# A change to a kernel

A Trainium2 kernel in raw Bass. Each change is traced through the code before it is run; then its result is given, and at the end why.

## The inputs

From the reference program:

~~~python
D_MODEL = 1024
BATCH = 1
SEQ = 256
DEPTH = 1
DEC_BATCH = 8
DEC_SEQ = 4
PAST_LEN = 256
PAGE_SIZE = 128
N_HEADS = 8
HEAD_DIM = D_MODEL // N_HEADS
N_KV_HEADS = 2
GROUP = N_HEADS // N_KV_HEADS
N_IDX_HEADS = 8
IDX_DIM = 64
TOPK_MAX = 256
Q_BLOCK = 128
D_CONV = D_MODEL
CONV_WIDTH = 31
N_SUBKEYS = 128
N_EXPERTS = N_SUBKEYS * N_SUBKEYS
PEER_HEADS = 8
PEER_KEY_DIM = 256
PEER_HALF = PEER_KEY_DIM // 2
PEER_TOPK = 16
PEER_CHUNK = 256
N_ADA = 6
EPS = 1e-6
NEG_INF = -1e30
SPLITS = (N_HEADS * HEAD_DIM, N_KV_HEADS * HEAD_DIM, N_KV_HEADS * HEAD_DIM,
          N_IDX_HEADS * IDX_DIM, IDX_DIM, N_IDX_HEADS, 2 * D_CONV, 2 * D_MODEL)
D_IN = sum(SPLITS)
F32 = jnp.float32
kernel_name = 'dsa_conformer_peer_adaln_decode_step'
~~~

The reference program's inputs, by name, type and shape:

~~~text
x_prompt: float32 [1, 256, 1024]
x_sample: float32 [8, 4, 1024]
cache_k: float32 [20, 128, 2, 128]
cache_v: float32 [20, 128, 2, 128]
cache_idx_k: float32 [20, 128, 64]
state_conv: float32 [8, 30, 1024]
page_table: int32 [8, 2]
c_prompt: float32 [1, 1024]
c_sample: float32 [8, 1024]
w_ada: float32 [1024, 6144]
b_ada: float32 [6144]
g_norm1: float32 [1024]
g_norm2: float32 [1024]
w_in: float32 [1024, 6216]
g_q: float32 [128]
g_k: float32 [128]
w_o_attn: float32 [1024, 1024]
w_dw: float32 [31, 1024]
b_dw: float32 [1024]
ln_g: float32 [1024]
ln_b: float32 [1024]
w_conv_out: float32 [1024, 1024]
w_out: float32 [1024, 1024]
w_q_peer: float32 [1024, 2048]
sub_keys1: float32 [128, 128]
sub_keys2: float32 [128, 128]
u_emb: float32 [16384, 1024]
v_emb: float32 [16384, 1024]
~~~

## The kernel

This version passes the check below. Parts that the changes do not touch are left out, as marked.

~~~python
from contextlib import ExitStack
import numpy as np
import concourse.bass as bass
from concourse import mybir
P = 128
D = 1024
KC = D // P
TP, NSEQ, TD = 256, 8, 4
TS = NSEQ * TD
T = TP + TS
NQ = TP // P
NT = NQ + 1
NG = 1 + NSEQ
H, KV = 8, 2
HG = H // KV
IH, ID = 8, 64
CW = 31
LEFT = CW - 1
PAGE, NPAGES = 128, 2
PAST = PAGE * NPAGES
PROMPT_TOPK = TP // 4
SAMPLE_TOPK = (PAST + TD) // 4
NSUB, PH, PTOP = 128, 8, 16
# ... lines 24 to 26 left out
R = 4
# ... lines 28 to 30 left out
CG = ADA_COLS // P
# ... lines 32 to 43 left out
for key in LINEAR:
# ... lines 45 to 48 left out
CW_ADA = 32
def spread(keys, start, each, every=1):
    out, n = [], start
    for i, key in enumerate(keys):
# ... lines 53 to 74 left out
POS = {("ada", g, s): i * R + s for i, g in enumerate(FIRST) for s in range(R)}
LOADS = [g * R + s for g in FIRST for s in range(R)]
for key in PLAN:
    if key[0] not in ("v", "turn"):
# ... lines 79 to 83 left out
MIXED = TP // 4
BEFORE = 32
# ... lines 86 to 101 left out
for key in BANKED:
    if key[0] in ("ki", "qi", "v", "gate_a", "gate_b", "turn", "peer_q"):
        n_evac += 1
        ACT_EVAC[key] = n_evac
    if key[0] in ("k", "q"):
# ... lines 107 to 109 left out
CUT = [key for key in PLAN if any(key[0] in kinds for kinds in STAGES) and key not in (("conv_a", 0), ("conv_g", 0))]
# ... lines 111 to 123 left out
def build(nc, a):
# ... lines 125 to 127 left out
    with ExitStack() as ctx:
        def sb(name, *shape, dt=f32):
            return ctx.enter_context(nc.sbuf_tensor(name, [P] + list(shape), dt))
        def sem(name):
            return ctx.enter_context(nc.semaphore(name))
# ... lines 133 to 140 left out
        with ExitStack() as before_gates:
            def sb_early(name, *shape, dt=f32):
                return before_gates.enter_context(nc.sbuf_tensor(name, [P] + list(shape), dt))
# ... lines 144 to 208 left out
        rz.at = z_at
# ... lines 210 to 225 left out
        r1.at = m_at
        s_prT = r1.take(NPAGES + 1, NSEQ * H * TD)
# ... lines 228 to 242 left out
        windows = xn[:, :, :].rearrange("p k t -> p (k t)")[:, 0:KC * NSEQ * (CW + 1)]\
            .rearrange("p (k b j) -> p k b j", b=NSEQ, j=CW + 1)
        ri = Region(big, i_at + NSEQ * NPAGES * PAGE)
        ri.at = i_at
# ... lines 247 to 251 left out
        assert late.at == KC * T
# ... lines 253 to 267 left out
        assert late.at <= NSUB * TP
        tail = Region(big, NBIG)
        tail.at = NSUB * TP
# ... lines 271 to 275 left out
        NHOT = 4
        parts = sb("parts", 4, TP)
        act = sb("act", 2, T)
        gate2 = sb("gate2", KC, NG)
        hot1 = sb("hot1", NHOT, 2, P, dt=f32r)
        hot2 = sb("hot2", NHOT, P, dt=f32r)
        act_bs = [parts[:, :, :], act_odd]
        pick_at = sb("pick_at", 3, TS, dt=u32)
# ... lines 284 to 295 stand in the diff
        x_dram = nc.dram_tensor("x_dram", [P, KC, T], f32, kind="Internal").ap()
        ps = [ctx.enter_context(nc.psum_tensor(f"ps{b}", [P, 512], f32)) for b in range(8)]
        lin, adab, stb, pa = ps[0:NBANK], ps[2], ps[3], ps[4:8]
        iota_ps = ps[7][:, 0:P]
# ... lines 300 to 314 left out
        u_done = sem("u_done")
        bank_done = sem("bank_done")
        o_done = sem("o_done")
        hi_ready = sem("hi_ready")
        lo_ready = sem("lo_ready")
# ... lines 320 to 322 left out
        s_picked = sem("s_picked")
        s_weighted = sem("s_weighted")
        row_in = [sem(f"row_in{s}") for s in range(NROW)]
        row_zero = sem("row_zero")
# ... lines 327 to 332 stand in the diff
        rhs_hi = sem("rhs_hi")
        rhs_lo = sem("rhs_lo")
        s_attn_hi = sem("s_attn_hi")
        s_attn_lo = sem("s_attn_lo")
# ... lines 337 to 342 left out
        w_hi = sem("w_hi")
# ... lines 344 to 434 left out
        gelued = sem("gelued")
        weighted = sem("weighted")
        y_out = sem("y_out")
        stored = sem("stored")
# ... lines 439 to 443 left out
        def _(sp):
            def load(n, slot):
                sp.dma_start(ring[:, slot, :], a["stream"][n]).then_inc(tile_loaded[slot], 16)
            def load_page(n):
                page = sp.value_load(pages[0:1, n:n + 1], min_val=0, max_val=a["cache_k"].shape[0] - 1)
                for dst, src in ((cache_i[0:ID, n], "cache_i"), (cache_i[ID:P, n], "cache_i"),
                                 (cache_k[:, n].rearrange("p v n -> p (v n)"), "cache_k"), (cache_v[:, n], "cache_v")):
                    sp.dma_start(dst, a[src][bass.ds(page, 1)].rearrange("o p n -> (o p) n")).then_inc(cache_in, 16)
            for n, at in enumerate(LOADS):
                if n < NWIDE:
                    sp.dma_start(wide_tiles[:, n], a["stream"][at]).then_inc(wide_loaded[n], 16)
                    continue
                if n >= NWIDE + R:
                    sp.wait_ge(tile_done, n - R + 1)
                load(at, n % R)
                if n in PAGE_AT:
                    sp.wait_ge(pages_in, 16)
                    load_page(PAGE_AT.index(n))
                late = n - POS["attn_out", 2]
                if 0 <= late < 2 * R:
                    sp.wait_ge(s_mixed, 1)
                    sp.dma_start(late_tiles[:, late], a["stream"][LATE[late]]).then_inc(late_loaded[late], 16)
                if n == POS["conv_out", 0]:
                    sp.wait_ge(qk_ready, len(QK))
                    sp.wait_ge(act_evac, ACT_EVAC["v", NT - 1])
                    sp.dma_start(a["kT"], kT).then_inc(stored, 16)
                    sp.dma_start(a["v_prompt"], vtok[:, 0:NQ, 0:KV * P]).then_inc(stored, 16)
                    sp.dma_start(a["v_sample"], vtok[0:TS, NQ, 0:KV * P]).then_inc(stored, 16)
                    sp.dma_start(a["kiT"], ki[0:ID]).then_inc(stored, 16)
            for c in range(R):
                sp.wait_ge(tile_done, NRING + c - R + 1)
                load(NLIN + c, slot_of(c))
            def load_expert(c, n):
                sp.wait_ge(hi_ready, c + 1)
                sp.wait_ge(lo_ready, c + 1)
                sp.dma_start(ring[:, slot_of(n), :],
                             a["stream"][bass.ds(c + (NLIN + R), 1)].rearrange("o p n -> (o p) n"))\
                    .then_inc(tile_loaded[slot_of(n)], 16)
            def u_turn(g):
                for n in range(R):
                    load_expert(g * R + n, n)
                    sp.wait_ge(gelued, g * R + (n + 1))
                    sp.dma_start(act_dram[:, bass.ds(g * R + n, 1), :].rearrange("p o t -> p (o t)"), act[:, n % 2, 0:TP])\
                        .then_inc(act_stored[n % 2], 16)
                    sp.dma_start(s_act_rows[bass.ds(g * R + n, 1)].rearrange("o p t -> (o p) t"), act[:, n % 2, TP:T])\
                        .then_inc(act_stored[n % 2], 16)
            with sp.Fori(0, NSUB // R - 2) as g:
                u_turn(g)
            sp.wait_ge(gate_copied, 2 * MIXED)
            for s in range(2):
                sp.wait_ge(act_stored[s], 32 * (NSUB // 2 - R))
            for b in range(2):
                sp.dma_start(act_bs[b], act_dram[:, b * R:(b + 1) * R, :]).then_inc(act_loaded[b], 16)
            with sp.Fori(NSUB // R - 2, NSUB // R) as g:
                u_turn(g)
            for s in range(2):
                sp.wait_ge(act_stored[s], 32 * NSUB // 2)
            def v_turn(g, b):
                sp.wait_ge(w_lo, g * R)
                sp.dma_start(act_bs[b], act_dram[:, bass.ds(g * R + R, R), :]).then_inc(act_loaded[b], 16)
# ... lines 504 to 507 left out
            with sp.Fori(0, 5) as g2:
                v_turn(g2 * 2 + 1, 0)
                v_turn(g2 * 2 + 2, 1)
            sp.dma_start(xe, x_dram).then_inc(x_loaded, 16)
# ... lines 512 to 523 stand in the diff
            nc.gpsimd.memset(cs, 0.0).then_inc(zeroed, 1)
            nc.gpsimd.memset(ones[:, :], 1.0).then_inc(zeroed, 1)
            nc.gpsimd.memset(eps, EPS).then_inc(zeroed, 1)
            nc.gpsimd.memset(zp[:, :, 0:LEFT], 0.0).then_inc(zeroed, 1)
# ... lines 528 to 540 left out
            def low_tiles(kinds):
                for n, key in enumerate(CUT):
# ... lines 543 to 572 left out
            pool.wait_ge(lin_lo, CUT.index(("attn_out", 0)))
# ... lines 574 to 576 left out
            pool.wait_ge(stored, 16 * 4)
            for n in range(2):
                pool.dma_start(sk[:, n], a["sub_keys"][n]).then_inc(peer_in, 16)
            low_tiles(("peer_q",))
# ... lines 581 to 587 left out
            for n in range(R):
                cut_low(n, n, *((u_done, n - 1) if n >= 2 else (tile_done, NRING)) if n else (tile_done, NRING - 1))
            with pool.Fori(1, NSUB // R) as g:
                for n in range(R):
                    cut_low(g * R + n, n, u_done, g * R + (n - 1))
# ... lines 593 to 601 left out
            pool.wait_ge(gate_copied, 2 * MIXED)
# ... lines 603 to 608 left out
            for j in range(TS):
                if j == 2:
                    pool.wait_ge(weighted, 18 + D // TP)
                if j >= NROW:
                    pool.wait_ge(row_summed, j - NROW + 1)
# ... lines 614 to 619 stand in the diff
                eng.wait_ge(*ready)
                nc.scalar.activation(xn[:, :, :], src[:, :, :], ACT.Square).then_inc(squares, 1)
            def root(value):
                eng.wait_ge(stats, value)
                nc.scalar.activation(rstd, stb[:, 0:T], ACT.Sqrt, bias=eps, scale=1.0 / D).then_inc(stat_r, 1)
# ... lines 625 to 630 left out
            nc.scalar.activation(cs[:, :, 0:NG], cT, ACT.Sigmoid).then_inc(c_sig, 1)
# ... lines 632 to 634 left out
            for i in range(NFIRST):
                eng.wait_ge(tile_done, (i + 1) * R)
                nc.scalar.activation(m_row[:, i], lin[i % 2][:, 0:P], ACT.Copy).then_inc(ada_copied, 1)
# ... lines 638 to 641 left out
            def group_copy(g):
# ... lines 643 to 645 left out
                nc.scalar.activation(m_row2[:, g % 2], adab[:, 0:P], ACT.Copy).then_inc(ada_copied, 1)
            def turned_copy(g):
                key = ("turn", g)
                eng.wait_ge(group_turned, g - NFIRST + 1)
                nc.scalar.activation(mod[:, g // 2, g % 2 * CG:(g % 2 + 1) * CG],
                                     lin[BANK[key]][:, 0:P].rearrange("p (c g) -> p c g", g=CW_ADA)[:, :, 0:NG],
                                     ACT.Copy).then_inc(act_evac, 1)
            def evac(key, dst, func=ACT.Copy):
                eng.wait_ge(tile_done, POS[key] + 1)
                nc.scalar.activation(dst, lin[BANK[key]][:, 0:T], func).then_inc(act_evac, 1)
            def cut_tile(key):
                n, at = CUT.index(key), POS[key]
                eng.wait_ge(tile_loaded[at % R], loaded(at))
# ... lines 659 to 661 left out
                nc.scalar.activation(split[:, n % 2, 0], ring[:, at % R, :], ACT.Copy).then_inc(lin_hi, 1)
            def cut_rhs(parts, src, k, ready, value, n=T):
                eng.wait_ge(ready, value)
                nc.scalar.activation(parts[:, 0, k * T:k * T + n], src[:, k, 0:n], ACT.Copy).then_inc(rhs_hi, 1)
# ... lines 666 to 668 left out
            for key in HEAD:
                kind, m = key[:2]
                if kind not in ("v", "turn", "ada"):
                    at = POS[key] + 1
                    while at in ADA_AT:
                        at += 1
                    if at in KEY_AT:
                        cut_tile(KEY_AT[at])
# ... lines 677 to 683 left out
                elif kind == "conv_g":
                    eng.wait_ge(tile_done, POS[key] + 1)
                    nc.scalar.activation(sig[:, m], lin[BANK[key]][:, 0:T], ACT.Sigmoid).then_inc(sig_ready, 1)
                    if m == 3:
                        eng.wait_ge(conv_in, 32)
                        nc.scalar.activation(zs[:, :, :, 0:LEFT], staged_s, ACT.Copy).then_inc(state_in, 1)
# ... lines 690 to 698 left out
                else:
# ... lines 700 to 702 left out
                    if key == ("q", 3):
                        eng.wait_ge(z_ready, 2 * KC)
                        nc.scalar.activation(staged_s, zs[:, :, :, TD:TD + LEFT], ACT.Copy).then_inc(conv_staged, 1)
                        nc.scalar.activation(staged_p, zp[:, :, TP:TP + LEFT], ACT.Copy).then_inc(conv_staged, 1)
# ... lines 707 to 735 left out
            for par in range(2):
                cols = slice(par * 128, par * 128 + 128)
                nc.scalar.activation(s_relu[:, :, cols], pa[par][:, 0:256].rearrange("p (m b) -> p m b", m=NPAGES),
                                     ACT.Relu, scale=IDX_SCALE).then_inc(s_relued, 1)
# ... lines 740 to 742 left out
            for n in range(KC):
                cut_tile(CUT[NHEAD + KC + n + 1])
                if n == 0:
                    for k in range(KC):
                        eng.wait_ge(y_normed, k + 1)
                        nc.scalar.activation(y[:, k], y[:, k], ACT.Silu, bias=cvec[:, 2, k:k + 1],
                                             scale=cvec[:, 1, k:k + 1]).then_inc(conv_ready, 1)
# ... lines 750 to 754 left out
            for n in range(NQ * H + 2):
# ... lines 756 to 768 left out
                if 1 <= n <= NQ * H:
# ... lines 770 to 774 left out
                    nc.scalar.activation(prT[:, m % 2, 0:keys], pa[2][:, 0:keys], ACT.Copy).then_inc(turned_copied, 1)
# ... lines 776 to 782 left out
                if n == 13:
                    eng.wait_ge(s_mixed_copied, 4)
                    nc.scalar.activation(hi_all[:, :, TP:T], attn[:, :, TP:T], ACT.Copy).then_inc(s_attn_hi, 1)
# ... lines 786 to 807 left out
            cut_tile(("peer_q", 0))
            eng.wait_ge(tile_done, POS["out", KC - 1] + 1)
            eng.wait_ge(h2_ready, 1)
            nc.scalar.activation(hi_all[:, :, TP:T], h2[:, :, TP:T], ACT.Copy).then_inc(s_rhs_hi, 1)
# ... lines 812 to 815 left out
            def cut_high(c, n, loaded, first=False):
                eng.wait_ge(tile_loaded[slot_of(n)], loaded)
                if not first:
                    eng.wait_ge(hi_used, c - 1)
                    eng.wait_ge(lo_ready, c - 1)
                nc.scalar.activation(split[:, (n + ODD) % 2, 0], ring[:, slot_of(n), :], ACT.Copy).then_inc(hi_ready, 1)
            def first_of(n):
                return 16 * (loads_before(n) + 1)
            eng.wait_ge(stored, 16 * 4)
            for n in range(2 * PH):
                if n + 1 < 2 * PH:
                    cut_tile(("peer_q", n + 1))
# ... lines 828 to 831 left out
                evac(("peer_q", n), qh[:, n])
                if n == 0:
                    for i in range(2):
                        eng.wait_ge(late_done, i + 1)
                        nc.scalar.activation(m_row2[:, i], pa[1 + i][:, 0:P], ACT.Copy).then_inc(late_copied, 1)
                if n == 2:
                    eng.wait_ge(late_turned, 1)
                    nc.scalar.activation(mod[:, 5], pa[3][:, 0:2 * P].rearrange("p (c g) -> p c g", g=CW_ADA)[:, :, 0:NG],
                                         ACT.Copy).then_inc(late_mod, 1)
                if n % 4 == 3:
                    for t in range(NQ):
                        m = n // 4 * NQ + t
                        eng.wait_ge(pscore, m + 1)
                        nc.scalar.activation(sc[:, t, n - 3:n + 1], pa[m % 4][:, :].rearrange("p (a b) -> p a b", b=NSUB),
                                             ACT.Copy).then_inc(pscore_copied, 1)
                    if n % 8 == 7:
                        pair = n // 8
                        eng.wait_ge(s_pscore, pair + 1)
                        nc.scalar.activation(sc[:, NQ, 2 * pair:2 * pair + 2],
                                             (adab, stb)[pair][:, 0:2 * NSUB].rearrange("p (a b) -> p a b", b=NSUB), ACT.Copy)\
                            .then_inc(s_pscore_copied, 1)
            def gelu(c, n, first=False):
                eng.wait_ge(u_done, c + 1)
                if not first:
                    eng.wait_ge(act_stored[n % 2], 32 * (c // 2))
                nc.scalar.activation(act[:, n % 2], ps[n % 2][:, 0:T], ACT.Gelu_apprx_tanh).then_inc(gelued, 1)
            eng.wait_ge(tile_done, NRING)
# ... lines 859 to 873 stand in the diff
                            both = ps[2 + 2 * (n % 2) + pair][:, :].rearrange("p (t a i) -> p a i t", t=2, a=2)
                            nc.scalar.activation(gate_mat[:, :, bass.ds(g * (4 * R) + (4 * (n - BEFORE) + 2 * pair), 2)],
                                                 both[:, 0], ACT.Copy).then_inc(gate_high, 1)
# ... lines 877 to 880 left out
            with eng.Fori(1, SOFTMAX // R) as g:
                turn(g, False)
            turn(SOFTMAX // R, False, exponentials)
            with eng.Fori(SOFTMAX // R + 1, TURN // R) as g:
                turn(g, False)
            for n in range(3):
                eng.wait_ge(picks_turned, n + 1)
                nc.scalar.activation(parts[:, n].bitcast(f32r) if n == 2 else parts[:, n], pa[n][:, 0:TP], ACT.Copy)\
                    .then_inc(picks_copied, 1)
# ... lines 890 to 903 stand in the diff
            eng.wait_ge(u_done, NSUB)
            v_turn(0, 0, first=True)
            v_turn(1, 1)
            with eng.Fori(1, NSUB // (2 * R) - 1) as g2:
                v_turn(g2 * 2, 0)
# ... lines 909 to 914 stand in the diff
            steps = [0]
            def step(ins):
                steps[0] += 1
# ... lines 918 to 924 left out
            def over_chunks(v):
                return v.unsqueeze(1).to_broadcast([P, KC, T])
            def wide(v):
                return v.unsqueeze(2).to_broadcast([P, NSEQ, TD])
            dve.wait_ge(c_sig, 1)
            V.tensor_tensor(cs[:, :, 0:NG], cs[:, :, 0:NG], cT, ALU.mult).then_inc(c_silu, 1)
# ... lines 931 to 940 left out
            for half in range(2):
                ks = slice(half * CG, (half + 1) * CG)
                dve.wait_ge(mod_turned, half + 1)
                scale, shift = (pa[half][:, i * P:(i + 1) * P].rearrange("p (c g) -> p c g", g=CW_ADA)[:, :, 0:NG]
                                for i in range(2))
                for which, turned_cols in ((1, scale), (0, shift)):
                    bias = badaT[:, which * KC + half * CG:which * KC + (half + 1) * CG]
                    step(V.tensor_tensor(mod[:, which, ks], turned_cols, bias.unsqueeze(2).to_broadcast([P, CG, NG]),
                                         ALU.add))
                settle(1)
                step(V.tensor_scalar(scl[:, 0, ks], mod[:, 1, ks], 1.0, None, ALU.add))
                settle()
                step(V.tensor_tensor(scl[:, 0, ks], scl[:, 0, ks],
                                     gnorm[:, 0, ks].unsqueeze(2).to_broadcast([P, CG, NG]), ALU.mult))
                settle()
                for k in range(half * CG, (half + 1) * CG):
                    smp = seq(hT[:, k, TP:T])
                    V.tensor_tensor(smp, seq(xn[:, k, TP:T]), wide(scl[:, 0, k, 1:NG]), ALU.mult).then_inc(h_ready, 1)
# ... lines 959 to 961 left out
                    V.tensor_tensor(smp, smp, wide(mod[:, 0, k, 1:NG]), ALU.add).then_inc(h_ready, 1)
            for k in range(KC):
                cols = slice(k * T, (k + 1) * T)
# ... lines 965 to 1024 left out
            for par in range(2):
                V.tensor_tensor(wi_diag[0:TS, par * 4:par * 4 + 4], wi[:, par].unsqueeze(2).to_broadcast([TS, 4, TS]),
                                ident[0:TS, 0:TS].unsqueeze(1).to_broadcast([TS, 4, TS]), ALU.mult).then_inc(s_wi, 1)
# ... lines 1028 to 1112 left out
            V.tensor_copy(s_of[0:TS].rearrange("p (b h t) -> p b h t", h=H, t=TD),
                          seq(ident[0:TS, 0:TS]).unsqueeze(2).to_broadcast([TS, NSEQ, H, TD])).then_inc(s_q_ready, 1)
# ... lines 1115 to 1133 left out
            for n in range(NQ * H):
# ... lines 1135 to 1182 left out
                if n == 12:
                    dve.wait_ge(s_out_turned, 1)
                    for g in range(2):
                        for kv in range(KV):
# ... lines 1187 to 1189 left out
                            at = TP + g * TS // 2
# ... lines 1191 to 1206 left out
            dve.wait_ge(act_evac, ACT_EVAC["turn", NGRP - 3])
# ... lines 1208 to 1351 left out
            V.tensor_tensor(parts[:, 3], pa[2][:, 0:TP], parts[:, 2], ALU.subtract).then_inc(gate_cut, 1)
# ... lines 1353 to 1360 left out
            def gate_sum(g, pair, odd):
                both = ps[2 + 2 * odd + pair][:, :].rearrange("p (t a i) -> p a i t", t=2, a=2)
# ... lines 1363 to 1365 left out
            def token_pairs(g, odd, first=False):
                for pair in range(2):
                    if not first:
# ... lines 1369 to 1372 left out
                    if not first:
# ... lines 1374 to 1376 left out
            with dve.Fori(1, MIXED // 2) as g:
                for odd in range(2):
                    token_pairs(g * 2 + odd, odd)
            for pair in range(2):
                dve.wait_ge(hot_used, 2 * (MIXED - 1) + pair + 1)
                gate_sum(MIXED - 1, pair, 1)
            dve.wait_ge(gate_copied, 2 * MIXED)
            def weights(g2, b, n):
                dve.wait_ge(act_loaded[b], g2 * 16 + 16)
                V.tensor_tensor(act_bs[b][:, n], act_bs[b][:, n],
                                gate_mat[:, bass.ds(g2 * (2 * R) + (b * R + n), 1)].rearrange("p o t -> p (o t)"),
                                ALU.mult).then_inc(weighted, 1)
            def low(c, b, n):
                dve.wait_ge(w_hi, c + 1)
                V.tensor_tensor(wr[:, n % 2, 1], act_bs[b][:, n], wr[:, n % 2, 0].bitcast(f32), ALU.subtract)\
                    .then_inc(w_lo, 1)
            def value_low(c, n, used, value):
                dve.wait_ge(hi_ready, c + (NSUB + 1))
                dve.wait_ge(used, value)
                V.tensor_tensor(split[:, (n + ODD) % 2, 1], ring[:, slot_of(n), :], split[:, (n + ODD) % 2, 0].bitcast(f32),
                                ALU.subtract).then_inc(lo_ready, 1)
            def scale_pick(j, turn, slot):
                col = bass.ds(j, 1)
                dve.wait_ge(row_in[slot], turn * 32 + 32)
# ... lines 1401 to 1408 left out
            def v_turns(g2, first=False, last=False, sparse=None, adds=ADDS):
                for i in range(2 * R):
                    b, n = divmod(i, R)
                    c = g2 * (2 * R) + i
                    if first and i == 0:
                        weights(g2, 0, 0)
                    low(c, b, n)
                    slot = adds.index(i) if sparse is not None and i in adds else None
                    if slot is not None:
                        scale_pick(sparse * NROW + slot, sparse, slot)
                    if i + 1 < 2 * R:
                        weights(g2, (i + 1) // R, (i + 1) % R)
                    elif not last:
                        weights(g2 + 1, 0, 0)
                    value_low(c, n, *((u_done, NSUB - 1 + i) if first and i < 2 else (o_done, c - 1)))
                    if slot is not None:
                        add_row(sparse * NROW + slot, slot)
            SPARSE, TURNS = 3, TS // NROW
            v_turns(0, first=True)
            with dve.Fori(1, SPARSE) as g2:
                v_turns(g2)
            dve.wait_ge(row_zero, 1)
            v_turns(SPARSE, sparse=0)
            with dve.Fori(SPARSE + 1, SPARSE + TURNS) as g2:
                v_turns(g2, sparse=g2 - SPARSE)
            v_turns(SPARSE + TURNS, sparse=TURNS, adds=ADDS[:TS % NROW])
            with dve.Fori(SPARSE + TURNS + 1, NSUB // (2 * R) - 1) as g2:
                v_turns(g2)
            v_turns(NSUB // (2 * R) - 1, last=True)
            dve.wait_ge(x_loaded, 16)
            def first_half(k):
                dve.wait_ge(bank_done, k + 1)
                V.scalar_tensor_tensor(ye[:, k, 0:TP], ps[k][:, 0:TP], gate2[:, k, 0:1], xe[:, k, 0:TP], ALU.mult, ALU.add)\
                    .then_inc(y_half, 1)
            def second_half(k):
                dve.wait_ge(y_half, k + 1)
                V.scalar_tensor_tensor(ye[:, k, 0:TP], ps[k][:, TP:2 * TP], gate2[:, k, 0:1], ye[:, k, 0:TP], ALU.mult,
                                       ALU.add).then_inc(y_out, 1)
# ... lines 1447 to 1463 stand in the diff
            def sums(src, *last_src):
                every = (src, *last_src)
                for n, part in enumerate(every):
                    last = MM(stb[:, 0:T], ones[:, :], part, start=(n == 0), stop=(n == len(every) - 1))
                last.then_inc(stats, 1)
            def bank_of(key):
                if key[0] != "conv_a":
                    free(BANKED.index(key))
# ... lines 1472 to 1484 left out
            def free(n):
# ... lines 1486 to 1494 left out
                elif kind == "out":
                    pe.wait_ge(x1_ready, 3 * m + 3)
                else:
# ... lines 1498 to 1504 stand in the diff
                rhs_h, rhs_l = (g_hi, g_lo) if stage % 2 else (h_hi, h_lo)
                hi, lo = (split[:, n % 2, part].rearrange("p (k m) -> p k m", m=P) for part in range(2))
                out = (bank_of(key) if halves in ((), (0,)) else lin[BANK[key]])[:, 0:T]
                for half in halves or range(2):
                    if half == 0:
                        pe.wait_ge(lin_hi, n + 1)
                        if key == ("peer_q", 0):
                            pe.wait_ge(s_rhs_hi, 1)
                        if key == ("attn_out", 0):
                            pe.wait_ge(s_attn_hi, 1)
                        for k in range(KC):
# ... lines 1516 to 1523 stand in the diff
                        pe.wait_ge(s_attn_lo, 1)
                    for k in range(half * KC // 2, (half + 1) * KC // 2):
                        if first:
                            pe.wait_ge(rhs_lo, stage * KC + k + 1)
                        last = MM(out, hi[:, k], rhs_l[:, k], start=False, stop=False)
                last.then_inc(lin_hi_used, 1) if 1 in (halves or range(2)) else None
                if halves == (0,):
                    return
                pe.wait_ge(lin_lo, n + 1)
                for k in range(KC):
                    last = MM(out, lo[:, k], rhs_h[:, k], start=False, stop=(k == KC - 1))
                last.then_inc(tile_done, 1)
# ... lines 1536 to 1550 left out
            def late_ada(i, s, j):
                if j == 0:
                    pe.wait_ge(late_loaded[i * R + s], 32)
                w = late_tiles[:, i * R + s].rearrange("p (j c m) -> p j c m", j=2, m=P)
                k = 2 * s + j
                for c in range(CG):
                    last = MM(pa[1 + i][c * CW_ADA:(c + 1) * CW_ADA, 0:P], cs[:, k], w[:, j, c], start=(k == 0),
                              stop=(k == KC - 1))
                if k == KC - 1:
                    last.then_inc(late_done, 1)
# ... lines 1561 to 1565 left out
            def turn_group(g):
                key = ("turn", g)
                free(BANKED.index(key))
# ... lines 1569 to 1572 left out
            for i, g in enumerate(FIRST):
# ... lines 1574 to 1580 left out
                if i % 2 == 1:
                    half = i // 2
# ... lines 1583 to 1617 left out
            for n in range(NQ * IH):
# ... lines 1619 to 1635 left out
                if n % 2 == 0:
                    for j in range(2):
                        t, h = divmod(n + j, IH)
                        half = slice(ID * j, ID * j + ID)
# ... lines 1640 to 1651 left out
            pe.wait_ge(cache_in, 16 * 4 * NSEQ * NPAGES)
            for m in range(NPAGES):
                for b in range(NSEQ):
                    for par in range(2):
                        half = slice(ID * par, ID * par + ID)
# ... lines 1657 to 1660 left out
            for par in range(2):
                half = slice(ID * par, ID * par + ID)
# ... lines 1663 to 1679 left out
            for n in range(NQ * H + 2):
# ... lines 1681 to 1686 left out
                if n >= 2:
                    m, half = divmod(n - 2, 2)
# ... lines 1689 to 1711 left out
                if n in (0, 3):
# ... lines 1713 to 1725 left out
                    for kv in range(KV):
                        for m in range(NPAGES + 1):
                            for i in range(4):
                                b = 4 * g + i
                                keys = cache_k[:, b * NPAGES + m, kv] if m < NPAGES else kT[:, kv, TP:T]
                                at = slice(m * P, (m + 1) * P) if m < NPAGES else slice(PAST, PAST + TS)
                                last = MM(stb[i * TS:(i + 1) * TS, at], s_q[:, kv, b], keys, start=False,
# ... lines 1733 to 1768 left out
            for n in range(KC):
                linear_cut(("attn_out", n))
            for n in range(KC):
                linear_cut(("out", n))
            def keep_busy(n):
                for _ in range(n):
                    MM(pa[3][:, 0:T], g_lo[:, 0, 0:P], g_lo[:, 0], start=True, stop=True)
            keep_busy(6)
# ... lines 1777 to 1789 stand in the diff
                        last = nc.tensor.transpose(pa[3][:, i * P:(i + 1) * P], m_row2[:, i], ident[:, :])
                    last.then_inc(late_turned, 1)
                if n % 4 == 3:
                    pe.wait_ge(act_evac, ACT_EVAC["peer_q", n])
# ... lines 1794 to 1810 left out
            def scores(c, n, first=False, gates=None):
                pe.wait_ge(hi_ready, c + 1)
                if not first:
                    pe.wait_ge(gelued, c - 1)
                u_hi, u_lo = (split[:, (n + ODD) % 2, part].rearrange("p (k m) -> p k m", m=P) for part in range(2))
                out = ps[n % 2][:, 0:T]
# ... lines 1817 to 1825 left out
                last.then_inc(u_done, 1)
# ... lines 1827 to 1830 left out
            with pe.Fori(1, TURN // R) as g:
# ... lines 1832 to 1841 left out
            def gate_tokens(q, n, pair, first=False):
                if not first:
                    pe.wait_ge(gate_copied, q * 2 + (pair - 3))
                pe.wait_ge(hot_ready, q * 2 + (pair + 1))
                for j in range(2):
                    s = 2 * pair + j
                    last = MM(ps[2 + 2 * (n % 2) + pair][:, j * 2 * P:(j + 1) * 2 * P], hot2[:, s],
                              hot1[:, s].rearrange("p a i -> p (a i)"), start=True, stop=True)
                last.then_inc(hot_used, 1)
            for n in range(R):
                scores(BEFORE + n, n, gates=lambda pair: gate_tokens(n, n, pair, n < 2))
            with pe.Fori(1, MIXED // R) as g:
                for n in range(R):
                    scores(g * R + (BEFORE + n), n, gates=lambda pair: gate_tokens(g * R + n, n, pair))
            with pe.Fori((BEFORE + MIXED) // R, NSUB // R) as g:
                for n in range(R):
                    scores(g * R + n, n)
            def outputs(c, n, first=False, last=False):
                v = [split[:, (n + ODD) % 2, part].rearrange("p (k m) -> p k m", m=P) for part in range(2)]
                w_both = wr[:, n % 2].rearrange("p a t -> p (a t)")
                def high(k):
                    return MM(ps[k][:, 0:2 * TP], v[0][:, k], w_both, start=first, stop=last)
                def lower(k):
                    return MM(ps[k][:, 0:TP], v[1][:, k], wr[:, n % 2, 0], start=False, stop=False)
                pe.wait_ge(hi_ready, c + (NSUB + 1))
                pe.wait_ge(w_lo, c + 1)
                if last:
                    pe.wait_ge(lo_ready, c + (NSUB + 1))
                    for k in range(KC):
                        lower(k)
                        high(k).then_inc(bank_done, 1)
# ... lines 1873 to 1879 stand in the diff
                for k in range(KC):
                    ins = lower(k)
                ins.then_inc(o_done, 1)
            def samples():
                pe.wait_ge(row_summed, TS)
                pe.wait_ge(y_out, 1)
# ... lines 1886 to 1892 stand in the diff
            with pe.Fori(1, NSUB // R - 1) as g:
                for n in range(R):
                    outputs(g * R + n, n)
            for n in range(R):
                outputs(NSUB - R + n, n, last=n == R - 1)
def constants():
# ... lines 1899 to 1902 left out
    t4 = np.arange(TD)
    key = np.arange(NPAGES)[None, :] * P + p[:, None]
    past = -slope[:, None] * (PAST + t4 - key[:, :, None, None])
    past = np.broadcast_to(past[:, :, None], (P, NPAGES, NSEQ, H, TD))
    ts = np.arange(TS)
    new = -slope[:, None] * (t4 - (ts % TD)[:, None, None])
    new = np.broadcast_to(new[:, None], (TS, NSEQ, H, TD))
    own = np.zeros((TS, PAST + TS))
    same = (ts[:, None] // TD == ts // TD) & (ts <= ts[:, None])
# ... lines 1912 to 1918 left out
def layouts(v):
# ... lines 1920 to 1927 left out
    tiles = {"conv_a": cut(w_conv[:, :D]), "conv_g": cut(w_conv[:, D:]), "ki": cut(np.concatenate([w_ki, w_ki], 1)),
             "qi": cut(w_qi), "k": cut(w_k), "q": cut(w_q), "gate_a": cut(w_gate[:, :D]), "gate_b": cut(w_gate[:, D:]),
             "conv_out": cut(v["w_conv_out"]), "attn_out": cut(v["w_o_attn"]), "out": cut(v["w_out"]),
             "peer_q": cut(v["w_q_peer"])}
# ... lines 1932 to 1934 left out
    for key, n in TILE.items():
# ... lines 1936 to 1981 left out
~~~

## The check

Each version is built for the chip and then run in the instruction-level simulator with its race detector on. The run must end, and the outputs must be finite and agree with the reference within bounds. A version can fail by a data race, a semaphore race, a deadlock, NaN or inf, wrong values, a read of memory that it has not written, or a refusal by the build. The simulator fills memory that was never written with NaN and refuses most reads of bytes that still belong to an earlier tile.

## Change 1, to the kernel above

~~~diff
--- before.py
+++ after.py
@@ -284,12 +284,14 @@
         pick_gate = pick_at[:, 2].bitcast(f32)
         pick_act = sb("pick_act", TS)
         fold = sb("fold", TS)
-        wr = rhs_parts[:, :, :].rearrange("p a n -> p (a n)")[:, 0:4 * TP].rearrange("p (s a t) -> p s a t", a=2, t=TP)
+        wr = hot1[:, :, :, :].rearrange("p n a i -> p (n a i)").rearrange("p (s a t) -> p s a t", a=2, t=TP)
         end = Region(big, NBIG)
         xe = end.take(KC, T)
         ye = end.take(KC, T)
         assert end.at <= 18 * TP
         dtmp = s_sum[:, 0:KC * TS]
+        SHARED = (1, 3, 5)
+        y_low = parts[:, 0:len(SHARED)]
         act_dram = nc.dram_tensor("act_dram", [P, NSUB, TP], f32, kind="Internal").ap()
         s_act_dram = nc.dram_tensor("s_act_dram", [NSUB * P * TS, 1], f32, kind="Internal").ap()
         s_act_rows = s_act_dram.rearrange("(c p t) o -> c p (t o)", p=P, t=TS)
@@ -327,6 +329,9 @@
         row_summed = sem("row_summed")
         s_folded = sem("s_folded")
         y_half = sem("y_half")
+        y_scaled = sem("y_scaled")
+        y_odd = sem("y_odd")
+        s_unfolded = sem("s_unfolded")
         s_scaled = sem("s_scaled")
         x_stored = sem("x_stored")
         x_loaded = sem("x_loaded")
@@ -512,12 +517,14 @@
             with sp.Fori(5, NSUB // (2 * R) - 1) as g2:
                 v_turn(g2 * 2 + 1, 0)
                 v_turn(g2 * 2 + 2, 1)
-            sp.wait_ge(s_scaled, 2)
-            for half in range(2):
-                ks = slice(half * KC // 2, (half + 1) * KC // 2)
-                sp.wait_ge(y_out, ks.stop)
-                sp.dma_start(a["yT"][:, ks], ye[:, ks]).then_inc(stored, 16)
-            sp.wait_ge(stored, 16 * 6)
+            for k in range(0, KC, 2):
+                sp.wait_ge(y_out, sum(n not in SHARED for n in range(k + 2)))
+                sp.wait_ge(y_odd, sum(n < k + 2 for n in SHARED))
+                if k == KC - 2:
+                    sp.wait_ge(s_scaled, 2)
+                    sp.dma_start(a["yT"][:, :, TP:T], ye[:, :, TP:T]).then_inc(stored, 16)
+                sp.dma_start(a["yT"][:, k:k + 2, 0:TP], ye[:, k:k + 2, 0:TP]).then_inc(stored, 16)
+            sp.wait_ge(stored, 16 * 9)
         @block.gpsimd
         def _(pool):
             pool.dma_start(pages[0:1, :], a["pages"]).then_inc(pages_in, 16)
@@ -614,6 +621,19 @@
                 if j >= 2:
                     gather_row(j)
                 gather_score(j)
+            pool.wait_ge(x_loaded, 16)
+            for i, k in enumerate(SHARED):
+                pool.wait_ge(y_scaled, i + 1)
+                pool.wait_ge(y_half, k + 1)
+                nc.gpsimd.tensor_tensor(ye[:, k, 0:TP], ye[:, k, 0:TP], y_low[:, i], ALU.add).then_inc(y_odd, 1)
+                if i == 1:
+                    pool.wait_ge(s_unfolded, 1)
+                    picked = dtmp.rearrange("p (k b t) -> p k b t", b=NSEQ, t=TD)
+                    nc.gpsimd.tensor_tensor(picked, picked, gate2[:, :, 1:NG].unsqueeze(3).to_broadcast([P, KC, NSEQ, TD]),
+                                            ALU.mult).then_inc(s_scaled, 1)
+                    pool.wait_ge(s_scaled, 1)
+                    nc.gpsimd.tensor_tensor(ye[:, :, TP:T], dtmp.rearrange("p (k c) -> p k c", c=TS), xe[:, :, TP:T],
+                                            ALU.add).then_inc(s_scaled, 1)
         @block.scalar
         def _(eng):
             def square_all(src, *ready):
@@ -859,15 +879,15 @@
             for c in range(R):
                 cut_high(c + 1, (c + 1) % R, first_of((c + 1) % R) + 16 * ((c + 1) // R), c == 0)
                 gelu(c, c, c < 2)
-            def turn(g, tokens4, behind_first=None):
+            def turn(g, tokens4, behind=None, at=0):
                 for n in range(R):
                     m = (n + 1) % R
                     cut_high(g * R + (n + 1), m, g * 16 + (first_of(m) + 16 * ((n + 1) // R)))
                     eng.wait_ge(u_done, g * R + (n + 1))
                     eng.wait_ge(act_stored[n % 2], g * 64 + 32 * (n // 2))
                     nc.scalar.activation(act[:, n % 2], ps[n % 2][:, 0:T], ACT.Gelu_apprx_tanh).then_inc(gelued, 1)
-                    if behind_first and n == 0:
-                        behind_first()
+                    if behind and n == at:
+                        behind()
                     if tokens4:
                         for pair in range(2):
                             eng.wait_ge(hot_used, g * (2 * R) + (2 * (n - BEFORE) + pair + 1))
@@ -890,14 +910,18 @@
             turn(TURN // R, False)
             with eng.Fori(BEFORE // R, (BEFORE + MIXED) // R) as g:
                 turn(g, True)
-            with eng.Fori((BEFORE + MIXED) // R, NSUB // R) as g:
+            with eng.Fori((BEFORE + MIXED) // R, NSUB // R - 1) as g:
                 turn(g, False)
+            def high_weights(g, b, n, first=False):
+                eng.wait_ge(weighted, g * R + (n + 1))
+                if not first:
+                    eng.wait_ge(o_done, g * R + (n - 1))
+                nc.scalar.activation(wr[:, n % 2, 0], act_bs[b][:, n], ACT.Copy).then_inc(w_hi, 1)
+            turn(NSUB // R - 1, False, lambda: high_weights(0, 0, 0, True), R - 2)
             def v_turn(g, b, first=False, last=False):
                 for n in range(R):
-                    eng.wait_ge(weighted, g * R + (n + 1))
-                    if not first or n >= 2:
-                        eng.wait_ge(o_done, g * R + (n - 1))
-                    nc.scalar.activation(wr[:, n % 2, 0], act_bs[b][:, n], ACT.Copy).then_inc(w_hi, 1)
+                    if not first or n:
+                        high_weights(g, b, n, first and n < 2)
                     m = (n + 1) % R
                     if not (last and n == R - 1):
                         cut_high(g * R + (NSUB + n + 1), m, g * 16 + (first_of(m) + 16 * (NSUB // R + (n + 1) // R)))
@@ -909,6 +933,12 @@
                 v_turn(g2 * 2 + 1, 1)
             v_turn(NSUB // R - 2, 0)
             v_turn(NSUB // R - 1, 1, last=True)
+            for i, k in enumerate(SHARED):
+                eng.wait_ge(bank_done, k + 1)
+                nc.scalar.activation(y_low[:, i], ps[k][:, TP:2 * TP], ACT.Copy, scale=gate2[:, k, 0:1]).then_inc(y_scaled, 1)
+                if i == 1:
+                    eng.wait_ge(s_folded, 1)
+                    nc.scalar.activation(dtmp, ps[0][:, 0:KC * TS], ACT.Copy).then_inc(s_unfolded, 1)
         @block.vector
         def _(dve):
             V = nc.vector
@@ -1447,17 +1477,11 @@
             first_half(0)
             for k in range(KC):
                 if k + 1 < KC:
+                    if k + 1 in SHARED:
+                        dve.wait_ge(y_scaled, SHARED.index(k + 1) + 1)
                     first_half(k + 1)
-                second_half(k)
-                if k == 4:
-                    dve.wait_ge(s_folded, 1)
-                    V.tensor_tensor(dtmp.rearrange("p (k b t) -> p k b t", b=NSEQ, t=TD),
-                                    ps[0][:, 0:KC * TS].rearrange("p (k b t) -> p k b t", b=NSEQ, t=TD),
-                                    gate2[:, :, 1:NG].unsqueeze(3).to_broadcast([P, KC, NSEQ, TD]), ALU.mult)\
-                        .then_inc(s_scaled, 1)
-                    dve.wait_ge(s_scaled, 1)
-                    V.tensor_tensor(ye[:, :, TP:T], dtmp.rearrange("p (k c) -> p k c", c=TS), xe[:, :, TP:T], ALU.add)\
-                        .then_inc(s_scaled, 1)
+                if k not in SHARED:
+                    second_half(k)
         @block.tensor
         def _(pe):
             MM = nc.tensor.matmul
@@ -1498,7 +1522,7 @@
                     pe.wait_ge(act_evac, ACT_EVAC[key])
             h_hi, h_lo = (rhs_parts[:, part].rearrange("p (k t) -> p k t", t=T) for part in range(2))
             g_hi, g_lo = (rhs_other[:, part].rearrange("p (k t) -> p k t", t=T) for part in range(2))
-            def linear_cut(key, *halves, between=None):
+            def linear_cut(key, *halves):
                 n = CUT.index(key)
                 stage, = (i for i, kinds in enumerate(STAGES) if key[0] in kinds)
                 first = n == 0 or CUT[n - 1][0] not in STAGES[stage]
@@ -1516,8 +1540,6 @@
                             if first:
                                 pe.wait_ge(rhs_hi, stage * KC + k + 1)
                             MM(out, hi[:, k], rhs_h[:, k], start=(k == 0), stop=False)
-                            if between:
-                                between(k)
                     if key == ("peer_q", 0) and half == 0:
                         pe.wait_ge(s_rhs_lo, 1)
                     if key == ("attn_out", 0) and half == 0:
@@ -1777,13 +1799,15 @@
             pe.wait_ge(chunk_sums, 4)
             pe.wait_ge(squares2, KC)
             sums(y[:, 0], y[:, KC - 1])
-            for s in range(R):
-                for j in range(2):
-                    late_ada(0, s, j)
-                    keep_busy(2)
+            for i in range(2):
+                for s in range(R):
+                    for j in range(2):
+                        late_ada(i, s, j)
+                if i == 0:
+                    keep_busy(4)
             pe.wait_ge(peer_in, 32)
             for n in range(2 * PH):
-                linear_cut(("peer_q", n), between=(lambda k: late_ada(1, k // 2, k % 2)) if n == 0 else None)
+                linear_cut(("peer_q", n))
                 if n == 1:
                     pe.wait_ge(late_copied, 2)
                     for i in range(2):
@@ -1873,7 +1897,9 @@
                         if k == 4:
                             samples()
                     return
-                for k in range(KC):
+                for k in (*range(2, KC), 0, 1) if first else range(KC):
+                    if first and k == 0:
+                        pe.wait_ge(gelued, NSUB)
                     ins = high(k)
                 ins.then_inc(hi_used, 1)
                 pe.wait_ge(lo_ready, c + (NSUB + 1))
@@ -1886,7 +1912,6 @@
                 for k in range(KC):
                     ins = MM(ps[0][:, k * TS:(k + 1) * TS], s_sum[:, k * P:(k + 1) * P], fold[:, :], start=True, stop=True)
                 ins.then_inc(s_folded, 1)
-            pe.wait_ge(gelued, NSUB)
             pe.wait_ge(gate_copied, 2 * MIXED)
             for n in range(R):
                 outputs(n, n, first=n == 0)
~~~

### Trace

1. Hunks in order.
   - `wr` moves from `rhs_parts` to `hot1`. `SHARED=(1,3,5)` and `y_low=parts[:,0:3]` are added.
   - New semaphores: `y_scaled`, `y_odd`, `s_unfolded`.
   - SP's tail stores `yT` in four k pairs plus one sample block, ending at `stored` 16*9.
   - Pool's tail adds `y_low` into `ye` and does the sample scaling.
   - ACT's `turn` gets `behind`/`at`. Turn 31 is peeled with `high_weights(0,0,0,True)` at n=2.
   - ACT's tail scales banks 1, 3 and 5 and copies ps[0] to `dtmp`.
   - DVE's tail waits on `y_scaled` and skips `second_half` for SHARED.
   - `linear_cut` loses `between`; `late_ada(1,..)` moves before `peer_q`.
   - The first `outputs` visits k=2..7,0,1, with `gelued` NSUB awaited at k=0.

2. Shape of `wr`. `hot1` is [P,4,2,128] f32r, 1024 elements per partition. With a=2 and t=256 this gives s=2, so [P,2,2,256], exactly full. ACT writes f32r, DVE reads part 0 through `.bitcast(f32)`, and `w_both` is 512 columns, one bank. The shape fits.

3. Is `hot1` still being read by the gate matmuls when ACT writes `wr`? The write waits `weighted`>=1. DVE's `weights(0,0,0)` comes after `dve.wait_ge(gate_copied, 2 * MIXED)`, and the last `gate_sum` follows `hot_used` 2*(MIXED-1)+pair+1, up to 128. PE's last read of `hot1` therefore precedes it, and the one-hot writers precede PE through `hot_ready`. Slot 1 is written next by v_turn n=1, behind `weighted`>=2. DVE's `low` writes part 1 after `w_hi`. For n=2, `o_done`>=1 frees slot 0. This closes on printed lines; any other user of `hot1` in unprinted lines cannot be seen.

4. Can ACT hang at the early `high_weights` in turn 31? It has issued gelu 126 and needs `weighted`>=1. DVE needs `act_loaded[0]`>=16. SP issues that load after 30 turns, with `act_stored` 32*60 per parity, so it needs gelus only up to c=119 and `gate_copied` 128. Nothing there needs gelu 127. DVE's `low(0)` then gets `w_hi` 1. No cycle exists.

5. Trips of the weight loop.
   - Turn 31 emits `w_hi` 1.
   - v_turn(0,0) skips n=0. n=1 has no `o_done` wait; n=2 awaits 1 and n=3 awaits 2.
   - v_turn(1,1) n=0 awaits `weighted` 5 and `o_done` 3.
   - The last, g=31 n=3, awaits `weighted` 128 and `o_done` 126.
   
   That is 128 increments in total, as before. The Fori 24..30 plus the static turn 31 covers the same chunks. `exponentials` still runs at n=0 through the default `at=0`.

6. PE's first `outputs`. The gelued wait used to protect all banks.
   - ps[0] and ps[1] hold scores 126 and 127. k=0 waits `gelued` 128, and k=1 follows it.
   - ps[2..5] are gate banks. `gate_copied` 128 is still awaited. ACT's high copies end with chunk 95, and `scores(127)` waited `gelued`>=126, which is later on ACT.
   - ps[6]: ACT's picks copy is likewise before gelu 126. DVE's read of `pa[2]` is before its gate increments.
   
   `hi_ready` 129 comes from `cut_high(128)` in turn 31 n=3, after `weighted` 1, and needs only `hi_used` 127. The order change alters no start flag: every bank's `high` precedes `lower`. This one is clean.

7. `late_ada(1)` writes ps[6] earlier. ACT's earlier read of it is the `prT` copy, which PE's attention products had to consume. Its operands wait on their own `late_loaded[...]` 32. SP's loads are issued by about `out` tile 1, before this point. The definition of `late_loaded`, which would show where the other increment of 16 comes from, is not printed. `keep_busy` uses ps[7] only. `late_done` still counts i=0, then i=1. Unprinted calls using `between` cannot be seen.

8. `y_low` over `parts`. The last b=0 turn is 30: SP's final iteration g2=14 loads turn 30 into b0 and turn 31 into b1. DVE's and ACT's reads of b0 finish before `w_lo` 128, since each `low` follows its `w_hi`. PE awaits `w_lo` 128 before any `bank_done`, and ACT awaits `bank_done`>=2. No DMA into `parts` remains outstanding, because `act_loaded` was awaited by `weights`.

9. Do ACT and DVE meet in one bank? ACT reads ps[1], then increments `y_scaled` to 1; DVE awaits 1 before `first_half(1)`. The same holds with 2 for ps[3] and 3 for ps[5]. The Trainium skill's PSUM page says two engines on the same bank and quadrant collide, reads included, so these waits are needed, and they are present. PE has finished the bank by `bank_done`.

10. ps[0]. `samples()` waits `y_out`>=1, the second half of k=0, which follows its first half. DVE reaches it after `y_scaled` 1, needing `bank_done` 2, while PE sits at k=4 with five banks issued. ACT reads ps[0] after `s_folded` 1. ACT at i=1 needs `bank_done` 4 and `s_folded`; PE goes on to k=5 afterwards, ACT gives `y_scaled` 3, and DVE passes `first_half(5)`. No cycle.

11. `dtmp` lies over `s_sum`, which the sample matmuls read. ACT's write follows `s_folded`, attached to the last matmul. Pool multiplies in place after `s_unfolded`, awaits `s_scaled` 1, then adds `xe` behind `x_loaded` 16. Pool operands are all SBUF: `ye`, `xe`, `parts`, `gate2`, `s_sum`, so the no-PSUM rule holds. Each core stays on its own partitions.

12. Pool's prompt adds: k=1 awaits `y_scaled` 1 and `y_half` 2; k=3 awaits 2 and 4; k=5 awaits 3 and 6. DVE no longer touches those `ye` rows afterwards. The value is x+gate·low bank half plus gate·high half, the same sum. `gate2`'s writer is unprinted; if it is on DVE before the value turns, `w_lo` and `bank_done` order ACT behind it.

13. `activation(..., ACT.Copy, scale=gate2[...])` takes a [P,1] fp32 scale. The Trainium skill's ScalarE page gives scale as an immediate or a per-partition pointer. For Copy only a separate operand handling is mentioned, and the restriction, if any, is not stated. A small doubt remains.

14. Stores. `y_out` targets 1,2,3,5 match second halves of 0,2,4,6,7. `y_odd` targets are 1,2,3,3. The sample store awaits `s_scaled` 2. `stored` is 4+5=9 DMAs, 144. All are reachable.

15. Weighing: no printed line gives a fault. The riskiest access is ACT's early `wr` write into `hot1`, closed by `dve.wait_ge(gate_copied, 2 * MIXED)` ahead of `weighted`. Next is the shared PSUM bank, closed by DVE's `y_scaled` wait. The forecast is a pass, with residual doubt in unprinted uses of `hot1` and in the Copy scale operand.

Verdict before the run: it passes the check (chance of passing: 84 in 100).

### Result

The version failed with a semaphore race.

~~~text
SemaphoreRace: DVE (I-5454) increments semaphore 126:lo_ready from 128 to 129 and is not ordered after PE (I-10322)'s wait for it >= 128, which can be met by Pool (I-1478) (incremented it to 128) and also by this update: on hardware the wait may pass after either.
~~~

## Trying a fix

The message sets DVE's `lo_ready` step 128 to 129, `value_low(0, ...)`, against PE's wait for 128, likely in the left-out part of `scores(127)`; Pool's 128 is `cut_low` of chunk 127. Formerly `low(0)` needed `w_hi` 1, which ACT gave after gelu 127 and thus after `u_done` 128. The peeled turn 31 gives it behind gelu 126, at `u_done` 127. `cut_high(128)` needs only `hi_used` and `lo_ready` 127, and `value_low` itself asks `u_done` `NSUB - 1 + 0`, 127. Nothing places DVE behind PE's wait or Pool's 128. The repair must restore that order: `u_done` 128 at i=0. Delaying `w_hi` would undo the early weights. The same order covers ACT's wait in `cut_high(129)` and SP's in `load_expert(127)`.

~~~diff
--- before.py
+++ after.py
@@ -1451,5 +1451,5 @@
                     elif not last:
                         weights(g2 + 1, 0, 0)
-                    value_low(c, n, *((u_done, NSUB - 1 + i) if first and i < 2 else (o_done, c - 1)))
+                    value_low(c, n, *((u_done, NSUB) if first and i < 2 else (o_done, c - 1)))
                     if slot is not None:
                         add_row(sparse * NROW + slot, slot)
~~~

`u_done` 128 ends `scores(127)`, so DVE's increment to 129 follows PE's wait and, through it, Pool's 128. The other waits for 128 are then safe, because their counted increments come first. `scores(127)` needs chunk 127's two parts and `gelued` 126, none of which waits for the value turns, so no cycle appears. No count changes. What remains is a second fault that this one hid, in the new tail or in unprinted uses of `hot1`. Chance of passing: 86 in 100.

The patched version passed the check.

The run confirms that `u_done` at `NSUB` orders DVE's first low part and that no second fault fails the check; the patched version was not run on a chip. It cures the fault and keeps the early weights, giving up only overlap of that low part with the last scores. PE's wait and the body of Pool's `cut_low` stand in left-out lines. "The repair must restore that order: `u_done` 128 at i=0" is too strict: a DVE wait for `lo_ready` >= 128 ahead of that increment would place it after Pool's and satisfy the rule below as well (not run). "needs only `hi_used` and `lo_ready` 127" is too narrow: `cut_high` also waits on `tile_loaded[slot_of(n)]`.

## Why change 1 failed

An increment that a wait did not count is safe when ordered after that wait, or after the increments it counted. Before the change, `w_hi` supplied that order by way of the last gelu.

A chip could be harmed too (not run). Pool's `cut_low` for chunk 127 awaits `u_done` at 126, so DVE's update could come first, and PE would multiply a low part that Pool has not finished.

The trace in hindsight. Step 4 is where it went wrong. It took the early `high_weights` and asked only "Can ACT hang", ending "No cycle exists". It saw that DVE "then gets `w_hi` 1" but stopped before the next DVE instruction that counts, `value_low`. Step 5 counted 128 increments of `w_hi` and did not ask what reaching 1 had implied. Step 6 looked at `hi_ready` 129 and the PSUM banks, not at `lo_ready`. Its claim that `hi_ready` 129 "needs only `hi_used` 127" is false: `cut_high(128)` also awaits its tile and `lo_ready` >= 127, and that value stops one short of Pool's increment for chunk 127. Step 15's "no printed line gives a fault" rests on these omissions.

The printed code showed the gap. `load_expert` awaits `lo_ready` at c + 1, so 128 is a live threshold where `lo_ready` passes from Pool to DVE. Reading `NSUB - 1 + i` at i=0 beside the moved `w_hi` leaves DVE's increment tied only to chunk 126. The patched version raises that one wait and leaves the early weights in place.

To carry over. When a signal is moved earlier, list what its old value implied, here `w_hi` = 1 implying `u_done` >= 128, and check each later increment and memory access that relied on it, on the waiting engine and on the engines that it releases in turn. Do this first where a semaphore passes from one producer engine to another.
